# A change to a kernel

A Trainium2 kernel in raw Bass. Each change is traced through the code before it is run; then its result is given, and at the end why.

## The inputs

From the reference program:

~~~python
D_MODEL = 1024
BATCH = 1
SEQ = 1024
DEPTH = 1
DEC_BATCH = 8
DEC_SEQ = 4
PAST_LEN = 1024
PAGE_SIZE = 128
A_HEADS = 8
A_HD = 64
A_QK = 2 * A_HD
A_DV = 2 * A_HD
ROPE_THETA = 10000.0
Q_BLOCK = 128
B_HEADS = 8
B_DK = 128
B_DV = 128
CONV_W = 4
DN_CHUNK = 64
D_FF = 2816
NORM_EPS = 1e-6
A_Q_WIDTH = A_HEADS * A_QK
A_V_WIDTH = A_HEADS * A_DV
B_K_WIDTH = B_HEADS * B_DK
B_V_WIDTH = B_HEADS * B_DV
CONV_CH = 2 * B_K_WIDTH + B_V_WIDTH
IN_SPLITS = (A_Q_WIDTH, A_Q_WIDTH, A_V_WIDTH, CONV_CH, B_V_WIDTH, B_HEADS, B_HEADS, D_MODEL, D_MODEL)
D_IN = sum(IN_SPLITS)
kernel_name = "hybrid_diffattn_gdn_macaron_step"
~~~

The reference program's inputs, by name, type and shape:

~~~text
x_prompt: float32 [1, 1024, 1024]
x_sample: float32 [8, 4, 1024]
cache_k: float32 [1, 80, 128, 8, 128]
cache_v: float32 [1, 80, 128, 8, 128]
state_conv: float32 [1, 8, 3, 3072]
state_delta: float32 [1, 8, 8, 128, 128]
page_table: int32 [8, 8]
ffn1_pre_norm: float32 [1, 1024]
ffn1_w_in: float32 [1, 1024, 5632]
ffn1_w_out: float32 [1, 2816, 1024]
ffn1_post_norm: float32 [1, 1024]
mix_pre_norm: float32 [1, 1024]
w_in: float32 [1, 1024, 9232]
conv_w: float32 [1, 4, 3072]
lambda_q1: float32 [1, 64]
lambda_k1: float32 [1, 64]
lambda_q2: float32 [1, 64]
lambda_k2: float32 [1, 64]
attn_subln: float32 [1, 128]
a_log: float32 [1, 8]
dt_bias: float32 [1, 8]
delta_norm: float32 [1, 128]
w_a_out: float32 [1, 1024, 1024]
w_b_out: float32 [1, 1024, 1024]
w_o: float32 [1, 1024, 1024]
mix_post_norm: float32 [1, 1024]
ffn2_pre_norm: float32 [1, 1024]
ffn2_w_in: float32 [1, 1024, 5632]
ffn2_w_out: float32 [1, 2816, 1024]
ffn2_post_norm: float32 [1, 1024]
~~~

## The kernel

This version passes the check below. Parts that the changes do not touch are left out, as marked.

~~~python
from contextlib import ExitStack
import numpy as np
import concourse.bass as bass
from concourse import mybir
ALU = mybir.AluOpType
ACT = mybir.ActivationFunctionType
F32 = mybir.dt.float32
F32R = mybir.dt.float32r
I32 = mybir.dt.int32
AX = mybir.AxisListType
P = 128
D = 1024
KT = D // P
# ... lines 14 to 18 left out
CH = T // 3
# ... lines 20 to 46 left out
C_SAME = C_MNEW + NB * NS
C_EPS = C_SAME + NS
C_COS = C_EPS + 4
NCONST = C_COS
NROPE = 2 * T
def shape_constants():
# ... lines 53 to 74 left out
    c[:, C_EPS] = EPS
    c[:, C_EPS + 1] = 4.0 * EPS
# ... lines 77 to 108 left out
def attention_heads(nc, m, w_in, o_hi_dram, o_lo_dram, gates, k_prompt, v_prompt, k_sample, v_sample, cache_k, cache_v, page_table):
# ... lines 110 to 130 left out
        after = {6: (3, 4, 5, 6, 7), 3: (5, 6), 0: ()}[extra]
# ... lines 132 to 154 left out
    with ExitStack() as ctx:
        sem = semaphores(nc, ctx, "at_")
# ... lines 157 to 255 left out
        def _(act):
# ... lines 257 to 259 left out
            def take(h, par, g):
                u, c = divmod(g, 3)
                n, k, (kind, x) = unit_of(h, par, u)
                bank = bank_of(h, k, g)
                wait(act, proj_mm, 3 * n + c - 5)
                if kind in "qk":
# ... lines 266 to 271 left out
                    for q in range(4):
                        dst = rotx[32 * q:32 * q + 32, g % 2, :]
                        src = m.ps[32 * (q ^ 1):32 * (q ^ 1) + 32, bank, 0:CH]
                        ins = nc.scalar.mul(dst, src, HD ** -0.5 if kind == "q" else 1.0)
                        ins.then_inc(rot_done, 1)
                elif kind == "v":
                    if h is not None:
                        act.wait_ge(filled, NF * h + 6)
                    nc.scalar.copy(v_raw[:, cols(c)], m.ps[:, bank, 0:CH]).then_inc(v_raw_done, 1)
                else:
# ... lines 282 to 284 left out
                    nc.scalar.copy(gb[:, s, cols(c)], m.ps[:, bank, 0:CH]).then_inc(gate_taken, 1)
# ... lines 286 to 305 left out
            def head(h, par, more):
                fb, ab = NF * h + 6, NA * h + 3
                placed, tail = slots(h)
                def value(i):
# ... lines 310 to 317 left out
                    nc.scalar.activation(dst[:, i, :], m.ps[:, 6 + order[f] % 2, 0:P], ACT.Copy,
                                         scale=inv[:, i % 2, 0:1]).then_inc(moved_act, 1)
                    act.wait_ge(moved_act, ab + by_act[f] + 1)
                    nc.scalar.activation(o_sq[:, :], dst[:, i, :], ACT.Square, accum_out=sums[:, i:i + 1]).then_inc(scaled, 1)
                for i in range(TT + 1):
                    if i < TT:
                        for a in range(2):
# ... lines 325 to 329 left out
                            nc.scalar.activation(pr[:, i % 2, a, 0:(i + 1) * P],
                                                 m.ps[:, 2 + 2 * a:4 + 2 * a, :].rearrange("p b k -> p (b k)")[:, 0:(i + 1) * P],
                                                 ACT.Exp, bias=nmax[:, i % 2, a:a + 1],
# ... lines 333 to 338 left out
                if more:
                    rows(h + 1, 1 - par)
                    act.wait_ge(scaled, TT * h + TT)
                    nc.scalar.activation(o_ln[:, :], o_ss[:, 0, :], ACT.Ln, scale=1.0 / P, bias=m.cst[:, C_EPS:C_EPS + 1]).then_inc(out_ln, 1)
                    act.wait_ge(out_ln, h + 1)
                    nc.scalar.activation(o_rs[:, :], o_ln[:, :], ACT.Exp, scale=-0.5).then_inc(out_rstd, 1)
                if tail is not None:
                    take(h, par, tail)
                if more:
                    for n in range(2):
# ... lines 349 to 352 left out
                        nc.scalar.activation(o_hi[:, n * 512:(n + 1) * 512], m.ps[:, 6 + order[f] % 2, :], ACT.Copy,
                                             scale=subln[:, 0:1]).then_inc(out_hi, 1)
# ... lines 355 to 357 left out
        def _(dve):
            def rotate_odd(g):
# ... lines 360 to 364 left out
                nc.vector.tensor_tensor(qk[:, 0, u, cols(c)], rotx[:, 1, :], cosx[:, 1, :], ALU.add).then_inc(roped_odd, 1)
# ... lines 366 to 413 left out
            def head(h, par, more):
                fb, db = NF * h + 6, ND * h + 3
                placed, tail = slots(h)
                for i in range(TT + 1):
                    if i < TT:
                        for a in range(2):
# ... lines 420 to 422 left out
                            nc.vector.tensor_tensor(s[:, i * P:(i + 1) * P], s[:, i * P:(i + 1) * P], m.cst[:, C_CAUS:C_CAUS + P],
                                                    ALU.add).then_inc(masked, 1)
# ... lines 425 to 441 left out
                    if i < TT:
                        dve.wait_ge(exp_done, 2 * TT * h + 2 * i + 2)
                        wait(dve, scaled, TT * h + i - 1)
                        nc.vector.reciprocal(inv[:, i % 2, :], den[:, i % 2, :]).then_inc(inv_done, 1)
# ... lines 446 to 449 left out
                        nc.vector.scalar_tensor_tensor(out=pr[:, i % 2, 0, 0:(i + 1) * P], in0=pr[:, i % 2, 1, 0:(i + 1) * P],
                                                       scalar=ratio[:, i % 2:i % 2 + 1], in1=pr[:, i % 2, 0, 0:(i + 1) * P],
                                                       op0=ALU.mult, op1=ALU.add).then_inc(mixed, 1)
# ... lines 453 to 474 left out
        def _(pool):
# ... lines 476 to 479 left out
            def rotate(h, par, g):
# ... lines 481 to 489 left out
                nc.gpsimd.tensor_tensor(qk[:, par, u, cols(c)], rotx[:, g % 2, :], cosx[:, g % 2, :], ALU.add).then_inc(roped, 1)
# ... lines 491 to 532 left out
        def _(pe):
# ... lines 534 to 542 left out
            def group(h, par, g):
                u, c = divmod(g, 3)
                n, k, (kind, x) = unit_of(h, par, u)
                bank = bank_of(h, k, g)
# ... lines 547 to 559 left out
                for f in range(KT):
                    w = slice(f * P, (f + 1) * P)
                    for i, (a, b) in enumerate(((m.w_hi, m.p_hi), (m.w_hi, m.p_lo), (m.w_lo, m.p_hi))):
                        mm = nc.tensor.matmul(m.ps[:, bank, 0:CH], a[:, k, w], b[:, f, cols(c)],
# ... lines 564 to 660 left out
def attention_sample(nc, m, cache_k, cache_v, o_dram, w_in):
# ... lines 662 to 667 left out
    with ExitStack() as ctx:
        sem = semaphores(nc, ctx, "sa_", m.keys_in + m.vals_in + [m.last_gate, m.gates_in])
# ... lines 670 to 741 left out
        def _(act):
# ... lines 743 to 751 left out
            def exps(n):
                act.wait_ge(neg_max, n + 1)
                wait(act, combined, n - 1)
                nc.scalar.activation(pr[:, n % 2, 0:PAST], m.ps[:, 4:6, :].rearrange("p b k -> p (b k)"), ACT.Exp,
                                     bias=nmax[:, n % 2:n % 2 + 1], accum_out=den[:, 0:1]).then_inc(exp_done, 1)
                nc.scalar.activation(pr[:, n % 2, PAST:PAST + NS], sn[:, 0:NS], ACT.Exp, bias=nmax[:, n % 2:n % 2 + 1],
# ... lines 758 to 760 left out
            nc.scalar.activation(m.o_ss[:, 1, :], m.o_ss[:, 0, :], ACT.Ln, scale=1.0 / P, bias=m.cst[:, C_EPS:C_EPS + 1]).then_inc(head_ln, 1)
            act.wait_ge(head_ln, 1)
            nc.scalar.activation(m.o_ss[:, 2, :], m.o_ss[:, 1, :], ACT.Exp, scale=-0.5).then_inc(head_rs, 1)
# ... lines 764 to 788 left out
        def _(dve):
# ... lines 790 to 793 left out
            def maxima(n):
# ... lines 795 to 797 left out
                nc.vector.tensor_tensor(sn[:, 0:NS], m.ps[:, 7, 0:NS], m.cst[:, C_MNEW + b * NS:C_MNEW + (b + 1) * NS], ALU.add).then_inc(masked, 1)
# ... lines 799 to 807 left out
            def weights(n):
                dve.wait_ge(exp_done, 2 * n + 2)
                nc.vector.tensor_tensor(sn[:, NS + 1:NS + 2], den[:, 0:1], den[:, 1:2], ALU.add).then_inc(den_done, 1)
                dve.wait_ge(den_done, n + 1)
                nc.vector.reciprocal(inv[:, 0:1], sn[:, NS + 1:NS + 2]).then_inc(inv_done, 1)
# ... lines 813 to 952 left out
def delta_heads(nc, m, w_in, w_next, gc_dram, oa_hi_dram, oa_lo_dram, oa_dram, o_dram, state, conv_prompt, conv_sample, delta_prompt, delta_sample):
    with ExitStack() as ctx:
        sem = semaphores(nc, ctx, "dl_")
        s_sq, s_summed, s_log, s_scale, s_normed, s_gained, s_stored = (
            sem("row_" + n) for n in ("sq", "summed", "log", "scale", "normed", "gained", "stored"))
# ... lines 958 to 979 left out
        row_in, row_hi, row_lo, s_high, s_low = (sem("row_" + n) for n in ("in", "hi", "lo", "s_high", "s_low"))
# ... lines 981 to 1010 left out
        with ExitStack() as early:
            s_hi, s_lo = (early.enter_context(nc.sbuf_tensor("dl_rows_" + n, [P, H * NS], F32R)) for n in ("hi", "lo"))
# ... lines 1013 to 1136 left out
        def _(act):
# ... lines 1138 to 1140 left out
            def take(h, kind, c, weights=True):
                n, k = unit(h, kind)
                bank = (k + c) % 2
                act.wait_ge(proj_mm, 3 * n + c + 1)
                if last(h) and kind == "q":
# ... lines 1146 to 1149 left out
                    nc.scalar.copy(xc[:, 0, cols(c)], m.ps[:, bank, 0:CH]).then_inc(taken, 1)
                    nc.scalar.copy(m.p_hi[:, H - 1, cols(c)], xc[:, 1, cols(c)]).then_inc(row_hi, 1)
                elif last(h):
                    if kind == "z" and c == 0:
                        act.wait_ge(q_scaled, 2 * h + 2)
                    nc.scalar.copy(m.acc_early[:, {"z": KT - 1, "k": 0, "v": 1}[kind], cols(c)], m.ps[:, bank, 0:CH]).then_inc(taken, 1)
                elif kind == "z":
                    if c == 0:
                        wait(act, out_done, 16 * h)
                    nc.scalar.activation(zs[:, cols(c)], m.ps[:, bank, 0:CH], ACT.Silu).then_inc(taken, 1)
                else:
# ... lines 1161 to 1164 left out
                    if c < 2:
                        nc.scalar.copy(xc[:, u, 3 + c * CH:3 + (c + 1) * CH], m.ps[:, bank, 0:CH]).then_inc(taken, 1)
                    else:
                        nc.scalar.copy(xc[:, u, 3 + 2 * CH:3 + LP], m.ps[:, bank, 0:LP - 2 * CH])
                        nc.scalar.copy(sample_cols(xc[:, u, :])[:, :, 3:7],
                                       m.ps[:, bank, LP - 2 * CH:CH].rearrange("p (b l) -> p b l", l=LS)).then_inc(taken, 1)
# ... lines 1171 to 1177 left out
            def first():
# ... lines 1179 to 1182 left out
                nc.scalar.activation(g_lg, g_lg, ACT.Ln, bias=m.cst[0:H, C_ONE:C_ONE + 1]).then_inc(g_logged, 1)
                act.wait_ge(s_summed, 1)
                nc.scalar.activation(rows_log, m.ps[:, 5, 0:H * NS], ACT.Ln, scale=1.0 / P, bias=m.cst[:, C_EPS:C_EPS + 1]).then_inc(s_log, 1)
# ... lines 1186 to 1201 left out
                nc.scalar.activation(rows_scale, rows_log, ACT.Exp, scale=-0.5).then_inc(s_scale, 1)
# ... lines 1203 to 1208 left out
            def out_root(h):
                act.wait_ge(o_eps, h + 1)
                nc.scalar.activation(ssq[:, 3, :, 1], ssq[:, 3, :, 0], ACT.Sqrt, scale=1.0 / P).then_inc(o_root, 1)
            def head(h):
# ... lines 1213 to 1242 left out
                nc.scalar.activation(ssq[:, 1, :, 1], ssq[:, 0, :, 1], ACT.Sqrt, bias=m.cst[:, C_EPS:C_EPS + 1]).then_inc(rooted, 1)
# ... lines 1244 to 1328 left out
        def _(dve):
# ... lines 1330 to 1346 left out
            def product(x, u, i):
                wgt = m.convw[:, bass.ds(x + u * H, 1), :].rearrange("p o w -> p (o w)")
                dve.wait_ge(conv_done, 12 * x + 4 * u + i)
                nc.vector.scalar_tensor_tensor(out=cs[:, u, 0:CO], in0=xc[:, u, i:i + CO], scalar=wgt[:, i:i + 1], in1=cs[:, u, 0:CO],
                                               op0=ALU.mult, op1=ALU.add).then_inc(conv_done, 1)
# ... lines 1352 to 1359 left out
            def row_norm(x, h):
                a, b = 4 * x, 4 * x + PARTS[x][0]
                if x == 0:
                    dve.wait_ge(o_root, h + 1)
                    nc.vector.reciprocal(ssq[:, 3, :, 1], ssq[:, 3, :, 1]).then_inc(o_rs, 1)
# ... lines 1365 to 1374 left out
            def first():
# ... lines 1376 to 1381 left out
                nc.vector.tensor_scalar(g_x[0:H, :].rearrange("p (c t) -> p c t", c=3), m.ps[0:H, 2:5, 0:CH], m.alog[0:H, 1:2], None, ALU.add).then_inc(g_shifted, 1)
# ... lines 1383 to 1385 left out
                nc.vector.scalar_tensor_tensor(out=g_na, in0=g_x[0:H, :], scalar=0.0, in1=g_lg, op0=ALU.max, op1=ALU.add).then_inc(g_soft, 1)
# ... lines 1387 to 1422 left out
            def head(h):
                more = not last(h)
                inner = not (isinstance(h, int) and h == 0)
                def sums(x):
                    a, b = 4 * x, 4 * x + PARTS[x][0]
                    dve.wait_ge(squared, 3 * h + x + 1)
                    nc.vector.tensor_reduce(ssq[:, 0, a:b, :], sqs[:, a:b, :, :], AX.X, ALU.add).then_inc(sum_sq, 1)
                def scale_columns():
                    dve.wait_ge(sum_sq, 3 * h + 3)
                    nc.vector.tensor_scalar(sc[:, QE, :], ssq[:, 0, :, 0], EPS * P * P, EPS * EPS * P * P, ALU.mult, ALU.add)
                    dve.wait_ge(staged, h + 1)
                    dve.wait_ge(rooted, h + 1)
                    nc.vector.reciprocal(sc[:, RS, :], ssq[:, 1, :, 1]).then_inc(scales, 1)
# ... lines 1436 to 1543 left out
                for t in range(TT):
# ... lines 1545 to 1548 left out
                    else:
                        dve.wait_ge(s_done, TT * h + t)
                        dve.wait_ge(o_mm, TT * h + t + 1)
                        nc.vector.scalar_tensor_tensor(out=st[:, :], in0=st[:, :], scalar=col[:, K_EGT, t:t + 1],
                                                       in1=m.ps[:, 6, 0:P],
                                                       op0=ALU.mult, op1=ALU.add).then_inc(s_done, 1)
# ... lines 1555 to 1559 left out
                    if t in (3, 5):
# ... lines 1561 to 1563 left out
                        nc.vector.tensor_tensor(sts[:, 4 * g:4 * g + 4, :], sts[:, 4 * g:4 * g + 4, :], bank4(3 + 4 * g, 4, P), ALU.add).then_inc(s_done_s, 1)
# ... lines 1565 to 1585 left out
                nc.vector.tensor_tensor(ssq[:, 3, :, 0], ssq[:, 3, :, 0], sc[:, QE, :], ALU.add).then_inc(o_eps, 1)
# ... lines 1587 to 1657 left out
        def _(pe):
# ... lines 1659 to 1662 left out
            def piece(h, kind, c, i=0, of=1):
# ... lines 1664 to 1669 left out
                lo, hi = len(terms) * i // of, len(terms) * (i + 1) // of
                for j in range(lo, hi):
# ... lines 1672 to 1913 left out
def ffn_units(nc, m, sem, w_in, w_out, d_hid, first_hi, first_lo, x, t_val, t_hi, t_lo, pair_mem, hid_hi, hid_lo, gb, rstd, pre, spans, acc, staged):
# ... lines 1915 to 1929 left out
    e.y_squared, e.y_copied, e.y_pooled, e.y_summed, e.y_logged, e.y_rooted = (
        sem(n) for n in ("y_squared", "y_copied", "y_pooled", "y_summed", "y_logged", "y_rooted"))
    e.y_normed, e.h_resid = sem("y_normed"), sem("h_resid")
    win = w_in.rearrange("o (f p) n -> p (o f) n", p=P)
    wout = w_out.rearrange("o (t p) n -> p (o t) n", p=P)
    HALF = KT // 2
# ... lines 1936 to 1939 left out
    WIDE = max(hi - lo for lo, hi in spans)
# ... lines 1941 to 1975 left out
    def y_scaled(act):
        for f in range(HALF):
            nc.scalar.activation(t_val[:, N4, f, :], x_quarter(1, 1, f), ACT.Copy, scale=gain(1, f)).then_inc(e.y2, 1)
# ... lines 1979 to 1991 left out
    def t_high(act):
# ... lines 1993 to 1998 left out
        for f in range(HALF):
            act.wait_ge(e.d1, f + 1)
            nc.scalar.activation(t_hi[:, T1, f, :], t_val[:, T1, f, :], ACT.Copy, scale=gain(0, f)).then_inc(e.t_split, 1)
# ... lines 2002 to 2101 left out
    def load_hid(sp, n):
        c, k = divmod(n, FT)
        lo, hi = spans[c]
# ... lines 2105 to 2111 left out
        sp.dma_start(staged(c, n % 4)[:, 0:hi - lo], d_hid[k, :, lo:hi]).then_inc(e.hid_full[n % 4], 16)
    def hid_high(act, n):
        c, k = divmod(n, FT)
        lo, hi = spans[c]
# ... lines 2116 to 2120 left out
        nc.scalar.copy(hid_hi[:, k, 0:hi - lo], staged(c, n % 4)[:, 0:hi - lo]).then_inc(e.hid_hi, 1)
    def hid_low(dve, n):
        c, k = divmod(n, FT)
        lo, hi = spans[c]
        dve.wait_ge(e.hid_hi, n + 1)
        nc.vector.tensor_tensor(hid_lo[:, k, 0:hi - lo], staged(c, n % 4)[:, 0:hi - lo], hid_hi[:, k, 0:hi - lo].bitcast(F32),
# ... lines 2127 to 2167 left out
    def scalar(act, t_free, during):
# ... lines 2169 to 2174 left out
        for t in range(2, FT):
            s = 7 * (t - 2)
            bank = 2 * (t % 2)
# ... lines 2178 to 2182 left out
            nc.scalar.copy(tmp[:, 2, :].rearrange("p (b n) -> p b n", b=2), m.ps[:, bank:bank + 2, 0:HB]).then_inc(e.p1, 1)
# ... lines 2184 to 2212 left out
    def scaled(out, bank, c):
        return nc.vector.tensor_tensor(out[:, cols(c)], m.ps[:, bank, 0:CH], rstd[:, cols(c)], ALU.mult)
# ... lines 2215 to 2240 left out
    def vector(dve, scale_in, between, during):
# ... lines 2242 to 2255 left out
        for t in range(2, FT):
# ... lines 2257 to 2274 left out
            nc.vector.tensor_tensor(u2, b, two(tmp[:, 2, :]), ALU.add).then_inc(e.u2, 1)
# ... lines 2276 to 2279 left out
            nc.vector.tensor_tensor(u3, c, u2, ALU.add).then_inc(e.u3, 1)
# ... lines 2281 to 2284 left out
            nc.vector.tensor_tensor(up[1], d, u3, ALU.add).then_inc(e.up_sum, 1)
# ... lines 2286 to 2294 left out
            nc.vector.tensor_tensor(up[0], c, u2, ALU.add).then_inc(e.up_sum, 1)
# ... lines 2296 to 2300 left out
            nc.vector.tensor_tensor(g[1], d, u2, ALU.add).then_inc(e.gate_sum, 1)
# ... lines 2302 to 2323 left out
    def gpsimd(pool, x_dead):
        t_differences(pool)
        x_dead()
        for t in range(2, FT):
# ... lines 2328 to 2335 left out
            nc.gpsimd.tensor_tensor(s_buf[:, 0, :], r[:, 1, 0:512], r[:, 1, 512:1024], ALU.add).then_inc(e.s_made, 1)
# ... lines 2337 to 2343 left out
    def product(pe, t, i):
# ... lines 2345 to 2348 left out
        bank = (own, 2 - own, 4, 6, own, 4, 6)[i]
# ... lines 2350 to 2380 left out
        for n in range(2):
            for f in range(HALF):
# ... lines 2383 to 2391 left out
                for q, (lo, y) in enumerate(((False, y_hi), (False, y_lo), (True, y_hi))):
                    mm = nc.tensor.matmul(m.ps[:, bank + n, 0:HB], w_slot(s, lo)[:, w], y, start=(i < 4 and f == 0 and q == 0),
                                          stop=((i >= 4 or i == 1) and f == HALF - 1 and q == 2), skip_group_check=True)
        mm.then_inc(e.up_mm, 1)
    def out_step(pe, h, o, k):
        u = h * FT + k
        c = h // 2
        lo, hi = spans[c]
        bank = 4 * (h % 2) + o
        for n, (low_part, y) in enumerate(((False, hid_hi), (False, hid_lo), (True, hid_hi))):
            mm = nc.tensor.matmul(m.ps[:, bank, 0:hi - lo], unit_slot(u, low_part)[:, o * P:(o + 1) * P], y[:, k, 0:hi - lo],
# ... lines 2403 to 2445 left out
    def result(j):
        c, o = divmod(j, KT)
        lo, hi = spans[c]
        return m.ps[:, o, 0:hi - lo], acc[:, o, 0:hi - lo]
    def total(c):
        lo, hi = spans[c]
        return flat[:, 0:hi - lo]
    def ring(c, o):
        lo, hi = spans[c]
        k = 1 + (o - 1) % 4
        return flat[:, k * WIDE:k * WIDE + hi - lo]
    def square(act, j):
        c, o = divmod(j, KT)
        act.wait_ge(e.out_mm, output_done(j))
        if o == 0:
            wait(act, e.y_normed, KT * c)
        elif o <= 4:
            wait(act, e.y_pooled, 7 * c)
        else:
            act.wait_ge(e.y_pooled, 7 * c + o - 4)
        nc.scalar.activation(ring(c, o) if o else total(c), result(j)[0], ACT.Square).then_inc(e.y_squared, 1)
    def copy_out(dve, j):
        dve.wait_ge(e.y_squared, j + 1)
        e.acc_free(dve, j)
        nc.vector.tensor_copy(result(j)[1], result(j)[0]).then_inc(e.y_copied, 1)
    def sum_pool(pool, c):
        for o in range(1, 8 if c < 2 else 4):
            pool.wait_ge(e.y_squared, KT * c + o + 1)
            if o > 1:
                pool.wait_ge(e.y_pooled, 7 * c + o - 1)
            nc.gpsimd.tensor_tensor(total(c), total(c), ring(c, o), ALU.add).then_inc(e.y_pooled, 1)
    def sum_y(pe, c, bank):
        lo, hi = spans[c]
        mean = m.cst[:, C_MEAN:C_MEAN + P]
        if c < 2:
            pe.wait_ge(e.y_copied, KT * c + bank + 1)
            pe.wait_ge(e.y_pooled, 7 * c + 7)
            nc.tensor.matmul(m.ps[:, bank, 0:hi - lo], mean, total(c), start=True, stop=True).then_inc(e.y_summed, 1)
        else:
            pe.wait_ge(e.y_pooled, 17)
            nc.tensor.matmul(m.ps[:, bank, 0:hi - lo], mean, total(c), start=True, stop=False)
            for o in range(4, KT):
                pe.wait_ge(e.y_squared, KT * c + o + 1)
                mm = nc.tensor.matmul(m.ps[:, bank, 0:hi - lo], mean, ring(c, o), start=False, stop=(o == KT - 1))
            mm.then_inc(e.y_summed, 1)
# ... lines 2491 to 2502 stand in the diff
                                       op0=ALU.mult, op1=ALU.mult).then_inc(e.y_normed, 1)
    e.load_first, e.load_second, e.high, e.high_first, e.low, e.low_first, e.first_chunk = load_first, load_second, high, high_first, low, low_first, first_chunk
    e.y_scaled, e.t_values = y_scaled, t_values
    e.sum_pool, e.sum_y, e.root_y, e.norm = sum_pool, sum_y, root_y, norm
    e.sync, e.scalar, e.vector, e.gpsimd, e.tensor = sync, scalar, vector, gpsimd, tensor
    return e
def tokens_ffn(nc, m, keep, x_prompt, x_sample, gains, subln, dnorm, lams, a_log, dt_bias, state_conv, conv_w, w_in, w_out, d_resid, d_x, d_hid, w_next):
    with ExitStack() as ctx:
        sem = semaphores(nc, ctx, "f1_")
        place = lambda to, n, s, d=F32: to.enter_context(nc.sbuf_tensor("f1_" + n, s, d))
        ident_in, const_in, gain_in, lam_in, conv_in, alog_in = (
            sem(n) for n in ("ident_in", "const_in", "gain_in", "lam_in", "conv_in", "alog_in"))
        row_in = [sem(f"row_in{i}") for i in range(TT + 1)]
        gain_turned, conv_turned, lam_spread, turned, moved = (sem(n) for n in ("gain_turned", "conv_turned", "lam_spread", "turned", "moved"))
        gain_there, conv_there, lam_s, lam_e, lam_f, lam_there, alog_exp = (
            sem(n) for n in ("gain_there", "conv_there", "lam_s", "lam_e", "lam_f", "lam_there", "alog_exp"))
        x_hi, x_lo, squared, halved, summed, logged, rooted = (
            sem(n) for n in ("x_hi", "x_lo", "squared", "halved", "summed", "logged", "rooted"))
        h_squared, h_pooled, h_summed, h_logged, h_rooted, u_done, u_hi, u_lo, qk_mm = (
            sem(n) for n in ("h_squared", "h_pooled", "h_summed", "h_logged", "h_rooted", "u", "u_hi", "u_lo", "qk_mm"))
        spilled, next_in, next_hi, next_lo = sem("spilled"), [sem(f"next_in{n}") for n in range(3)], sem("next_hi"), sem("next_lo")
        x_spilled, res_in = sem("x_spilled"), sem("res_in")
        HALF = KT // 2
        NG, NR, CT = 6 * KT + 2, NB * (CW - 1), CONV_CH // P
        KIND = HALF * (T // 2)
        with ExitStack() as early:
            pair_mem = (place(early, "s", [P, 4, 512]), place(early, "ex_hi", [P, 2, 512], F32R), place(early, "ex_lo", [P, 2, 512], F32R),
                        place(early, "raw_odd", [P, 2, D]), place(early, "tmp", [P, 3, T // 2]))
        with ExitStack() as early:
            place(early, "s_again", [P, 4, 512])
            acc, res, u_ring = place(early, "acc", [P, KT, CH]), place(early, "res", [P, KT, CH]), place(early, "u_ring", [P, 2, CH])
        m.resid = place(ctx, "resid", [P, KT, T])
# ... lines 2535 to 2562 left out
        e = ffn_units(nc, m, sem, w_in, w_out, d_hid, m.w_hi, m.w_lo, m.resid, t_val, t_hi, t_lo, pair_mem, hid_hi, hid_lo, gb[:, :, :], rstd, 0,
                      [(c * CH, (c + 1) * CH) for c in range(3)], acc, staged)
# ... lines 2565 to 2571 left out
        def _(sp):
# ... lines 2573 to 2597 left out
            sp.dma_start(d_x, m.resid[:, :, :]).then_inc(x_spilled, 16)
            def res_load(c):
# ... lines 2600 to 2604 left out
                sp.dma_start(res[:, :, :], d_x[:, :, cols(c)]).then_inc(res_in, 16)
            def res_spill(c):
                sp.wait_ge(e.h_resid, 2 * c + 2)
                sp.dma_start(d_resid[:, :, cols(c)], res[:, :, :]).then_inc(spilled, 16)
# ... lines 2609 to 2626 left out
        def _(act):
# ... lines 2628 to 2637 left out
            def split(c):
                act.wait_ge(gain_there, 1)
                act.wait_ge(moved, tiles_of(c))
                for f in range(KT):
                    nc.scalar.activation(m.p_hi[:, f, cols(c)], m.resid[:, f, cols(c)], ACT.Copy, scale=m.gain[:, f:f + 1]).then_inc(x_hi, 1)
            def square(c):
                for a in range(2):
                    nc.scalar.activation(squares(c, a), m.resid[:, HALF * a:HALF * (a + 1), cols(c)], ACT.Square).then_inc(squared, 1)
            def log(c):
                act.wait_ge(summed, c + 1)
                nc.scalar.activation(rstd[:, cols(c)], m.ps[:, 6 + (c + 1) % 2, 0:CH], ACT.Ln, scale=1.0, bias=m.cst[:, C_EPS:C_EPS + 1]).then_inc(logged, 1)
            def root(c):
                act.wait_ge(logged, c + 1)
                nc.scalar.activation(rstd[:, cols(c)], rstd[:, cols(c)], ACT.Exp, scale=-0.5).then_inc(rooted, 1)
# ... lines 2652 to 2672 left out
            def h_square(c):
                for a in range(2):
                    act.wait_ge(e.h_resid, 2 * c + a + 1)
                    f = slice(HALF * a, HALF * (a + 1))
                    nc.scalar.activation(acc[:, f, :], res[:, f, :], ACT.Square).then_inc(h_squared, 1)
            def h_root(c):
                act.wait_ge(h_summed, c + 1)
                nc.scalar.activation(h_total, m.ps[:, 5, 0:CH], ACT.Ln, scale=1.0, bias=m.cst[:, C_EPS:C_EPS + 1]).then_inc(h_logged, 1)
                act.wait_ge(h_logged, c + 1)
                nc.scalar.activation(h_total, h_total, ACT.Exp, scale=-0.5).then_inc(h_rooted, 1)
# ... lines 2683 to 2685 left out
            def high_last_u(a):
                act.wait_ge(u_done, KT * 2 + HALF * (a + 1))
                f = slice(HALF * a, HALF * (a + 1))
                nc.scalar.copy(m.p_hi[:, f, cols(2)], acc[:, f, :]).then_inc(u_hi, 1)
# ... lines 2690 to 2722 left out
        def _(dve):
            def move(i):
# ... lines 2725 to 2727 left out
                nc.vector.tensor_copy(m.resid[:, :, i * P:i * P + n],
                                      m.ps[:, k:k + 2, :].rearrange("p b (f t) -> p (b f) t", t=P)[:, :, 0:n]).then_inc(moved, 1)
            def split(c):
                for f in range(KT):
                    dve.wait_ge(x_hi, KT * c + f + 1)
                    nc.vector.scalar_tensor_tensor(out=m.p_lo[:, f, cols(c)], in0=m.resid[:, f, cols(c)], scalar=m.gain[:, f:f + 1],
# ... lines 2734 to 2738 left out
            nc.vector.tensor_reduce(lrow[0:1, 6, 0:2], lrow[0:1, 4:6, :], AX.X, ALU.add).then_inc(lam_s, 1)
# ... lines 2740 to 2742 left out
            nc.vector.scalar_tensor_tensor(out=lrow[0:1, 7, 2:3], in0=lrow[0:1, 7, 0:1], scalar=LAM_INIT,
                                           in1=lrow[0:1, 7, 1:2], op0=ALU.add, op1=ALU.subtract).then_inc(lam_f, 1)
# ... lines 2745 to 2769 left out
            nc.vector.scalar_tensor_tensor(out=m.comb[:, :], in0=m.cst[:, C_MINUS:C_MINUS + 16], scalar=m.lam[:, 1:2],
                                           in1=m.cst[:, C_POS:C_POS + 16], op0=ALU.mult, op1=ALU.add).then_inc(lam_there, 1)
# ... lines 2772 to 2774 left out
            def resid(c, a):
                dve.wait_ge(e.y_normed, KT * c + HALF * (a + 1))
                dve.wait_ge(res_in, 16 * (c + 1))
                f = slice(HALF * a, HALF * (a + 1))
                nc.vector.tensor_tensor(res[:, f, :], res[:, f, :], acc[:, f, :], ALU.add).then_inc(e.h_resid, 1)
            def scale_u(c, f):
                dve.wait_ge(h_rooted, c + 1)
                wait(dve, u_lo, KT * c + f - 1)
                nc.vector.scalar_tensor_tensor(out=u_ring[:, f % 2, :], in0=res[:, f, :], scalar=m.gain[:, PRE + f:PRE + f + 1],
# ... lines 2784 to 2787 left out
            def scale_last_u(f):
                if f == 0:
                    dve.wait_ge(h_rooted, 3)
                nc.vector.scalar_tensor_tensor(out=acc[:, f, :], in0=res[:, f, :], scalar=m.gain[:, PRE + f:PRE + f + 1],
                                               in1=h_total, op0=ALU.mult, op1=ALU.mult).then_inc(u_done, 1)
            def low_last_u(a):
                dve.wait_ge(u_hi, 2 * KT + a + 1)
                f = slice(HALF * a, HALF * (a + 1))
                nc.vector.tensor_tensor(m.p_lo[:, f, cols(2)], acc[:, f, :], m.p_hi[:, f, cols(2)].bitcast(F32), ALU.subtract).then_inc(u_lo, 1)
            def low_next(n):
                dve.wait_ge(next_hi, n + 1)
                dst, hi = (next_w_lo[:, n, :], next_w_hi[:, n, :]) if n < 2 else (m.w_lo[:, 0, :], m.w_hi[:, 0, :])
                src = m.plain[:, n // 2, :, 2 * CH + n % 2 * P:2 * CH + n % 2 * P + P]
                nc.vector.tensor_tensor(dst.rearrange("p (f n) -> p f n", n=P), src, hi.bitcast(F32).rearrange("p (f n) -> p f n", n=P),
                                        ALU.subtract).then_inc(next_lo, 1)
            def during(h, k):
                c = h // 2 - 1
                if h in (2, 4):
# ... lines 2806 to 2808 left out
                    elif k in (12, 13):
                        resid(c, k - 12)
# ... lines 2811 to 2826 left out
            for a in range(2):
                for f in range(HALF * a, HALF * (a + 1)):
                    e.norm(dve, 2, f, POST)
                resid(2, a)
# ... lines 2831 to 2836 left out
        def _(pool):
            for c in range(3):
                pool.wait_ge(squared, 2 * c + 2)
                nc.gpsimd.tensor_tensor(squares(c, 0), squares(c, 0), squares(c, 1), ALU.add).then_inc(halved, 1)
# ... lines 2841 to 2843 left out
            def h_pool(c):
                pair = HALF // 2
                for a in range(2):
                    f = HALF * a
                    pool.wait_ge(h_squared, 2 * c + a + 1)
                    nc.gpsimd.tensor_tensor(acc[:, f:f + pair, :], acc[:, f:f + pair, :], acc[:, f + pair:f + HALF, :], ALU.add).then_inc(h_pooled, 1)
                pool.wait_ge(h_pooled, 3 * c + 2)
                nc.gpsimd.tensor_tensor(acc[:, 0:pair, :], acc[:, 0:pair, :], acc[:, HALF:HALF + pair, :], ALU.add).then_inc(h_pooled, 1)
# ... lines 2852 to 2857 left out
        def _(pe):
# ... lines 2859 to 2911 left out
            def sum_h(c):
                pe.wait_ge(h_pooled, 3 * c + 3)
                pe.wait_ge(e.y_copied, KT * c + 6)
                for f in range(2):
                    mm = nc.tensor.matmul(m.ps[:, 5, 0:CH], m.cst[:, C_MEAN:C_MEAN + P], acc[:, f, :], start=(f == 0), stop=(f == 1))
                mm.then_inc(h_summed, 1)
            def sum_last_h(a):
                pe.wait_ge(h_squared, 4 + a + 1)
                for f in range(HALF * a, HALF * (a + 1)):
                    mm = nc.tensor.matmul(m.ps[:, 5, 0:CH], m.cst[:, C_MEAN:C_MEAN + P], acc[:, f, :], start=(f == 0), stop=(f == KT - 1))
# ... lines 2922 to 2938 left out
                    elif k == 18:
                        sum_h(h // 2 - 1)
            def bank_free(h, o):
                if h in (3, 5) and o == 0:
                    pe.wait_ge(e.y_logged, (h - 1) // 2)
                elif h in (3, 5) and o == 1:
                    pe.wait_ge(h_logged, (h - 1) // 2)
            e.tensor(pe, during, bank_free)
            pe.wait_ge(e.y_copied, 20)
            e.sum_y(pe, 2, 2)
            pe.wait_ge(e.y_copied, 24)
            next_unit(0, 0)
            next_unit(0, 1)
            sum_last_h(0)
            next_unit(1, 0)
            sum_last_h(1)
            next_unit(1, 1)
            pe.wait_ge(e.y_logged, 3)
            next_unit(2, 0)
            pe.wait_ge(h_logged, 3)
            next_unit(2, 1)
def outputs_ffn(nc, m, keep, w_a, w_b, w_o, gates, ob_dram, d_resid, d_hid, w_in, w_out, y_prompt, y_sample):
    with ExitStack() as ctx:
        sem = semaphores(nc, ctx, "op_", [m.last_states])
        place = lambda to, n, s, d=F32: to.enter_context(nc.sbuf_tensor("op_" + n, s, d))
        raw_full, gate_in = [sem("raw_in0"), sem("raw_in1")], [sem("gate_in0"), sem("gate_in1")]
        BUFS = 4
        ob_in = [sem(f"ob_in{k}") for k in range(BUFS)]
        hi_done, lo_done, prod, taken, moved, opened, scaled = (sem(n) for n in ("o_hi", "o_lo", "prod", "taken", "moved", "opened", "scaled"))
        ob_hi, ob_lo, merged_hi, merged_lo = (sem(n) for n in ("ob_hi", "ob_lo", "merged_hi", "merged_lo"))
        squared, pooled, summed, logged, rooted = (sem(n) for n in ("squared", "pooled", "summed", "logged", "rooted"))
        normed, added, x_hi, x_lo = (sem(n) for n in ("normed", "added", "x_hi", "x_lo"))
# ... lines 2971 to 2976 stand in the diff
        SPANS = [(0, 3 * P), (3 * P, 6 * P), (6 * P, T)]
        with ExitStack() as early:
            q_hi, q_lo = place(early, "q_hi", [P, KT, T], F32R), place(early, "q_lo", [P, KT, T], F32R)
        with ExitStack() as early:
            first_hi, first_lo = place(early, "first_hi", [P, 2, D], F32R), place(early, "first_lo", [P, 2, D], F32R)
            sq_mid, sq_last = place(early, "sq_mid", [P, 2, HALF, CH]), place(early, "sq_last", [P, HALF, CH])
            place(early, "sq_gap", [P, 4 * KIND - 4 * D - 3 * HALF * CH])
            stage, sq_first, sq_last_half = place(early, "stage", [P, 3, HALF, CH]), place(early, "sq_first", [P, 2, HALF, CH]), place(early, "sq_last_half", [P, HALF, CH])
        with ExitStack() as early:
            place(early, "t_hi_again", [P, 4 * KIND])
            t_val = place(early, "t_val", [P, 4, HALF, T // 2])
        with ExitStack() as early:
            hid_hi, hid_lo = place(early, "hid_hi", [P, FT, 3 * P], F32R), place(early, "hid_lo", [P, FT, 3 * P], F32R)
        t_hi, t_lo = place(ctx, "t_hi", [P, 4, HALF, T // 2], F32R), place(ctx, "t_lo", [P, 4, HALF, T // 2], F32R)
        gb = place(ctx, "gb", [P, 2, T])
        pair_mem, acc = m.pair_mem, m.acc_chunk
        def h_squares(c, a):
            if c == 2:
                return (sq_last, sq_last_half)[a][:, :, :]
            return (sq_first, sq_mid)[c][:, a, :, :]
        other_half = m.plain[:, 0, :, :].rearrange("p f t -> p (f t)")
        res = other_half[:, HALF * T:HALF * T + KT * 3 * P].rearrange("p (f t) -> p f t", f=KT)
        def staged_hid(c, k):
            return m.plain[:, 0, k, 0:3 * P] if c == 0 else m.plain[:, 0, k, T - 3 * P:T]
        sums, sq_even = gb[:, 0, :], gb[:, 1, :]
        spare = m.cst[:, C_TRI:C_TRI + T]
        e = ffn_units(nc, m, sem, w_in, w_out, d_hid, first_hi, first_lo, m.acc, t_val, t_hi, t_lo, pair_mem, hid_hi, hid_lo, gb[:, :, :], spare, 4 * KT,
                      SPANS, acc, staged_hid)
        block = ctx.enter_context(nc.Block())
        yp = y_prompt.rearrange("o (t p) d -> (o t) p d", p=P)
        ident = m.cst[:, C_ID:C_ID + P]
        lows = m.plain[:, 1, :, :].rearrange("p f t -> p (f t)")
# ... lines 3009 to 3020 left out
        def staged(j):
            return m.fin_rows[:, :, :].rearrange("p t d -> p (t d)")[:, 0:T] if j == KT - 1 else m.acc[:, DONE + (j if j < BUFS else j - 3), :]
# ... lines 3023 to 3029 left out
        def _(sp):
# ... lines 3031 to 3046 left out
            def spill(c):
                sp.wait_ge(added, 2 * c + 2)
                sp.dma_start(d_resid[:, :, cols(c)], m.acc[:, :, cols(c)]).then_inc(spilled, 16)
# ... lines 3050 to 3078 left out
            def res_load(c):
                lo, hi = SPANS[c]
                if c == 0:
                    sp.wait_ge(e.y_copied, 1)
                else:
                    sp.wait_ge(e.h_resid, 2 * c)
                sp.dma_start(res[:, :, 0:hi - lo], d_resid[:, :, lo:hi]).then_inc(res_in, 16)
# ... lines 3086 to 3104 left out
        def _(act):
# ... lines 3106 to 3114 left out
            def merge(f):
                act.wait_ge(taken, 3 * (KT + f) + 3)
                nc.scalar.copy(m.p_hi[:, f, :], m.acc[:, f, :]).then_inc(merged_hi, 1)
            def empty(n, c):
                act.wait_ge(prod, made(n, c))
                act.wait_ge(merged_lo, n - 2 * KT + 1)
                nc.scalar.copy(m.acc[:, n % KT, cols(c)], m.ps[:, 3 * (n % 2) + c, 0:CH]).then_inc(moved, 1)
            def square(n):
# ... lines 3123 to 3125 left out
                nc.scalar.activation(sums if n == 2 * KT else sq_even, m.acc[:, n % KT, :], ACT.Square).then_inc(squared, 1)
            def square_last(n, c):
                act.wait_ge(moved, made(n, c) - MOVED)
                act.wait_ge(pooled, 5)
                nc.scalar.activation((sq_even if n == A else spare)[:, cols(c)], m.acc[:, n % KT, cols(c)], ACT.Square).then_inc(squared, 1)
            def root(k):
                act.wait_ge(summed, k + 1)
                dst = (sums if k < 3 else spare)[:, cols(k % 3)]
                nc.scalar.activation(dst, m.ps[:, 6 + k % 2, 0:CH], ACT.Ln, scale=1.0, bias=m.cst[:, C_EPS:C_EPS + 1]).then_inc(logged, 1)
                act.wait_ge(logged, k + 1)
                nc.scalar.activation(dst, dst, ACT.Exp, scale=-0.5).then_inc(rooted, 1)
            def split(c, f):
                act.wait_ge(added, 2 * c + f // HALF + 1)
                nc.scalar.activation(m.p_hi[:, f, cols(c)], m.acc[:, f, cols(c)], ACT.Copy, scale=m.gain[:, PRE + f:PRE + f + 1]).then_inc(x_hi, 1)
            def h_square(c):
                for a in range(2):
                    nc.scalar.activation(h_squares(c, a), m.acc[:, HALF * a:HALF * (a + 1), cols(c)], ACT.Square).then_inc(h_squared, 1)
            nc.scalar.activation(m.fin_ssq[:, 3, :, 1], m.fin_ssq[:, 3, :, 0], ACT.Sqrt, scale=1.0 / P).then_inc(fin_root, 1)
# ... lines 3144 to 3227 left out
        def _(dve):
# ... lines 3229 to 3236 left out
            def merge(f):
                dve.wait_ge(merged_hi, f + 1)
                nc.vector.tensor_tensor(m.p_lo[:, f, :], m.acc[:, f, :], m.p_hi[:, f, :].bitcast(F32), ALU.subtract).then_inc(merged_lo, 1)
# ... lines 3240 to 3245 left out
            nc.vector.reciprocal(m.fin_ssq[:, 3, :, 1], m.fin_ssq[:, 3, :, 1]).then_inc(fin_scale, 1)
            dve.wait_ge(fin_scale, 1)
            nc.vector.tensor_tensor(m.fin_rows[:, :, :], m.fin_rows[:, :, :], m.fin_ssq[:, 3, :, 1:2].to_broadcast([P, TT + 1, P]), ALU.mult).then_inc(fin_normed, 1)
            def open_done(n):
                dve.wait_ge(opened, n + 1)
                dst = m.acc[:, row_of_unit(n), :]
# ... lines 3252 to 3261 left out
            for n in range(DONE, A):
# ... lines 3263 to 3272 left out
                for c in range(3):
                    bank = m.ps[:, 3 * (n % 2) + c, 0:CH]
                    dst = m.acc[:, row_of_unit(n), cols(c)]
# ... lines 3276 to 3279 left out
                    if n < KT:
                        nc.vector.tensor_tensor(dst, bank, g, ALU.mult).then_inc(taken, 1)
                    elif n < 2 * KT:
                        nc.vector.tensor_tensor(g, bank, g, ALU.mult).then_inc(scaled, 1)
                        dve.wait_ge(scaled, 3 * (n - KT) + c + 1)
                        nc.vector.tensor_tensor(dst, dst, g, ALU.add).then_inc(taken, 1)
                low(n + 2)
            def norm(c):
                dve.wait_ge(rooted, c + 1)
                for f in range(KT):
                    x = m.acc[:, f, cols(c)]
                    nc.vector.scalar_tensor_tensor(out=x, in0=x, scalar=m.gain[:, POST + f:POST + f + 1], in1=sums[:, cols(c)],
                                                   op0=ALU.mult, op1=ALU.mult).then_inc(normed, 1)
                for a in range(2):
# ... lines 3294 to 3296 left out
                    x = m.acc[:, HALF * a:HALF * (a + 1), cols(c)]
                    nc.vector.tensor_tensor(x, x, stage[:, j % 3, :, :], ALU.add).then_inc(added, 1)
            def split(c):
                for f in range(KT):
                    dve.wait_ge(x_hi, KT * c + f + 1)
                    nc.vector.scalar_tensor_tensor(out=m.p_lo[:, f, cols(c)], in0=m.acc[:, f, cols(c)], scalar=m.gain[:, PRE + f:PRE + f + 1],
                                                   in1=m.p_hi[:, f, cols(c)].bitcast(F32), op0=ALU.mult, op1=ALU.subtract).then_inc(x_lo, 1)
            e.low_first(0)
            norm(0)
            e.low_first(1)
            split(0)
            norm(1)
            split(1)
            norm(2)
            e.low(2, 0)
            split(2)
            e.low(3, 1)
            def rooted_chunk(c):
                e.t_values(dve, c)
                dve.wait_ge(rooted, 3 + c + 1)
            def resid(c, a):
                lo, hi = SPANS[c]
                dve.wait_ge(e.y_normed, KT * c + HALF * (a + 1))
                dve.wait_ge(res_in, 16 * (c + 1))
                f = slice(HALF * a, HALF * (a + 1))
                x = acc[:, f, 0:hi - lo]
                nc.vector.tensor_tensor(x, x, res[:, f, 0:hi - lo], ALU.add).then_inc(e.h_resid, 1)
            def during(h, k):
                c = h // 2 - 1
                if h in (2, 4):
                    if 8 <= k < 12:
                        e.norm(dve, c, 2 * (k - 8), 5 * KT)
                        e.norm(dve, c, 2 * (k - 8) + 1, 5 * KT)
                    elif k in (12, 13):
                        resid(c, k - 12)
            def acc_free(dve, j):
                if j % KT == 0:
                    wait(dve, turned, 3 * (j // KT))
            e.acc_free = acc_free
            e.vector(dve, rooted_chunk, lambda: e.t_values(dve, HALF - 1), during)
# ... lines 3337 to 3343 stand in the diff
        @block.gpsimd
        def _(pool):
            def halve(c):
                pool.wait_ge(h_squared, 2 * c + 2)
                nc.gpsimd.tensor_tensor(h_squares(c, 0), h_squares(c, 0), h_squares(c, 1), ALU.add).then_inc(halved, 1)
            for n in range(2 * KT + 1, A):
                pool.wait_ge(squared, n - 2 * KT + 1)
                if n > 2 * KT + 1:
                    pool.wait_ge(pooled, n - 2 * KT - 1)
                nc.gpsimd.tensor_tensor(sums, sums, sq_even, ALU.add).then_inc(pooled, 1)
            for c in range(3):
                pool.wait_ge(squared, 6 + 2 * c + 1)
                pool.wait_ge(pooled, 5)
                nc.gpsimd.tensor_tensor(sums[:, cols(c)], sums[:, cols(c)], sq_even[:, cols(c)], ALU.add).then_inc(pooled, 1)
            halve(1)
# ... lines 3359 to 3364 stand in the diff
        def _(pe):
            def unit(n, c):
                k = n % 2
                xh, xl = (q_hi, q_lo) if n // KT == 1 else (m.p_hi, m.p_lo)
                if n in (2 * KT, 2 * KT + 1):
                    pe.wait_ge(taken, 3 * (n - 2) + c + 1)
                elif n >= 2 * KT:
                    pe.wait_ge(moved, made(n - 2, c) - MOVED)
                elif n >= DONE + 2:
                    pe.wait_ge(taken, 3 * (n - 2) + c + 1)
                for f in range(KT):
                    if n == 2 * KT and c == 0:
                        pe.wait_ge(merged_lo, f + 1)
                    for j, (a, x) in enumerate(((m.w_hi, xh), (m.w_hi, xl), (m.w_lo, xh))):
                        mm = nc.tensor.matmul(m.ps[:, 3 * k + c, 0:CH], a[:, k, f * P:(f + 1) * P], x[:, f, cols(c)],
                                              start=(f == 0 and j == 0), stop=(f == KT - 1 and j == 2))
                mm.then_inc(prod, 1)
            def sum_post(c):
                pe.wait_ge(pooled, 5 + c + 1)
                pe.wait_ge(squared, 6 + 2 * c + 2)
                wait(pe, logged, c - 1)
                mean = m.cst[:, C_MEAN:C_MEAN + P]
                nc.tensor.matmul(m.ps[:, 6 + c % 2, 0:CH], mean, sums[:, cols(c)], start=True, stop=False)
                nc.tensor.matmul(m.ps[:, 6 + c % 2, 0:CH], mean, spare[:, cols(c)], start=False, stop=True).then_inc(summed, 1)
            def sum_pre(c):
                pe.wait_ge(logged, c + 2)
                if c == 0:
                    pe.wait_ge(h_squared, 2)
                else:
                    pe.wait_ge(halved, c)
                n = KT if c == 0 else HALF
                for f in range(n):
                    mm = nc.tensor.matmul(m.ps[:, 6 + (c + 1) % 2, 0:CH], m.cst[:, C_MEAN:C_MEAN + P], h_squares(c, f // HALF)[:, f % HALF, :],
                                          start=(f == 0), stop=(f == n - 1))
# ... lines 3399 to 3439 left out
            def turn_half(i, a):
                c = min(i // 3, 2)
                lo = i * P - SPANS[c][0]
                n = P if i < TT else NS
                for f in range(HALF):
                    mm = nc.tensor.transpose(m.ps[0:n, pair(i) + a, f * P:(f + 1) * P], acc[:, HALF * a + f, lo:lo + n], ident)
                return mm
            def turn(i):
                if i % 3 == 0:
                    pe.wait_ge(e.h_resid, 2 * (i // 3) + 2)
                    pe.wait_ge(e.y_copied, KT * (i // 3) + KT)
                elif i % 3 == 1:
                    pe.wait_ge(e.y_logged, i // 3 + 1)
                else:
                    pe.wait_ge(row_act, i - 1)
                turn_half(i, 0)
                turn_half(i, 1).then_inc(turned, 1)
            def during(h, k):
                if h in (2, 4):
                    c = h // 2 - 1
                    if k == 5:
                        e.sum_y(pe, c, 4)
                    elif k == 17:
                        turn(3 * c)
                    elif k == 18:
                        turn(3 * c + 1)
                    elif k == 21:
                        turn(3 * c + 2)
            def bank_free(h, o):
                if h in (3, 5):
                    pe.wait_ge(row_act, 3 * ((h - 1) // 2) - (1 if o < 2 else 0))
            e.tensor(pe, during, bank_free)
            pe.wait_ge(e.y_copied, 20)
# ... lines 3473 to 3479 stand in the diff
                        mm.then_inc(turned, 1)
def program(nc, io):
    with ExitStack() as ctx:
        def sb(name, shape, dt=F32, to=ctx):
            return to.enter_context(nc.sbuf_tensor(name, shape, dt))
        m = Memory()
        m.d_const, m.d_rope = io["c_const"], io["c_rope"]
        d_resid = nc.dram_tensor("d_resid", (P, KT, T), F32, kind="Internal").ap()
        d_x = nc.dram_tensor("d_x", (P, KT, T), F32, kind="Internal").ap()
        d_hid = nc.dram_tensor("d_hid", (FT, P, T), F32, kind="Internal").ap()
        d_gates = nc.dram_tensor("d_gates", (2 * KT, P, T), F32, kind="Internal").ap()
        d_oa = nc.dram_tensor("d_oa", (P, T), F32, kind="Internal").ap()
        d_oa_hi = nc.dram_tensor("d_oa_hi", (H, P, T), F32, kind="Internal").ap()
        d_oa_lo = nc.dram_tensor("d_oa_lo", (H, P, T), F32, kind="Internal").ap()
        d_gc = nc.dram_tensor("d_gc", (H, T), F32, kind="Internal").ap()
        d_ob = nc.dram_tensor("d_ob", (H, P, T), F32, kind="Internal").ap()
        m.cst = sb("cst", [P, NCONST])
        m.gain = sb("gain", [P, 6 * KT + 2])
        m.cst8 = sb("conv_state", [P, CONV_CH // P, NB * (CW - 1)])
        m.convw = sb("conv_weight", [P, CONV_CH // P, CW])
        m.alog = sb("alog", [H, 4])
        m.lam = sb("lam", [P, 2])
        m.comb = sb("comb", [P, 16])
        with ExitStack() as early:
            m.plain = sb("plain", [P, 2, KT, T], to=early)
        m.p_hi = sb("p_hi", [P, KT, T], F32R)
        m.p_lo = sb("p_lo", [P, KT, T], F32R)
        m.w_raw = sb("w_raw", [P, 2, D])
        with ExitStack() as early:
            m.second = sb("second", [P, NPAGE, H // 2 * P], to=early)
        m.w_hi = sb("w_hi", [P, 2, D], F32R)
        m.w_lo = sb("w_lo", [P, 2, D], F32R)
        m.ps = ctx.enter_context(nc.psum_tensor("ps", [P, 8, 512], F32))
# ... lines 3513 to 3555 left out
        m.acc = m.acc_early
# ... lines 3557 to 3582 left out
~~~

## The check

Each version is built for the chip and then run in the instruction-level simulator with its race detector on. The run must end, and the outputs must be finite and agree with the reference within bounds. A version can fail by a data race, a semaphore race, a deadlock, NaN or inf, wrong values, a read of memory that it has not written, or a refusal by the build. The simulator fills memory that was never written with NaN and refuses most reads of bytes that still belong to an earlier tile.

## Change 1, to the kernel above

~~~diff
--- before.py
+++ after.py
@@ -2491,12 +2491,18 @@
     def root_y(act, c, bank):
         lo, hi = spans[c]
         act.wait_ge(e.y_summed, c + 1)
+        if c == 2:
+            nc.scalar.activation(total(c), m.ps[:, bank, 0:hi - lo], ACT.Sqrt, scale=4.0, bias=m.cst[:, C_EPS + 1:C_EPS + 2]).then_inc(e.y_logged, 1)
+            return
         nc.scalar.activation(total(c), m.ps[:, bank, 0:hi - lo], ACT.Ln, scale=4.0, bias=m.cst[:, C_EPS + 1:C_EPS + 2]).then_inc(e.y_logged, 1)
         act.wait_ge(e.y_logged, c + 1)
         nc.scalar.activation(total(c), total(c), ACT.Exp, scale=-0.5).then_inc(e.y_rooted, 1)
     def norm(dve, c, f, post):
         y = result(KT * c + f)[1]
         if f == 0:
+            if c == 2:
+                dve.wait_ge(e.y_logged, c + 1)
+                nc.vector.reciprocal(total(c), total(c)).then_inc(e.y_rooted, 1)
             dve.wait_ge(e.y_rooted, c + 1)
             dve.wait_ge(e.y_copied, KT * c + KT)
         nc.vector.scalar_tensor_tensor(out=y, in0=y, scalar=m.gain[:, post + f:post + f + 1], in1=total(c),
@@ -2971,6 +2977,7 @@
         h_squared, halved, spilled, res_in = (sem(n) for n in ("h_squared", "halved", "spilled", "res_in"))
         turned, row_act, row_dve, stored = (sem(n) for n in ("turned", "row_act", "row_dve", "stored"))
         stage_in = [sem(f"stage_in{k}") for k in range(3)]
+        last_resid = sem("last_resid")
         fin_root, fin_scale, fin_normed, fin_turned, fin_gated = (sem("fin_" + n) for n in ("root", "scale", "normed", "turned", "gated"))
         HALF = KT // 2
         KIND = HALF * (T // 2)
@@ -3337,7 +3344,7 @@
             for a in range(2):
                 for f in range(HALF * a, HALF * (a + 1)):
                     e.norm(dve, 2, f, 5 * KT)
-                resid(2, a)
+            resid(2, 1)
             dst, src = row_out(7)
             dve.wait_ge(turned, 8)
             nc.vector.tensor_copy(dst, src).then_inc(row_dve, 1)
@@ -3359,6 +3366,11 @@
             halve(2)
             pool.wait_ge(summed, 4)
             e.gpsimd(pool, lambda: pool.wait_ge(spilled, 48))
+            lo, hi = SPANS[2]
+            pool.wait_ge(e.y_normed, KT * 2 + HALF)
+            pool.wait_ge(res_in, 48)
+            x = acc[:, 0:HALF, 0:hi - lo]
+            nc.gpsimd.tensor_tensor(x, x, res[:, 0:HALF, 0:hi - lo], ALU.add).then_inc(last_resid, 1)
             for c in range(3):
                 e.sum_pool(pool, c)
         @block.tensor
@@ -3473,7 +3485,10 @@
             e.sum_y(pe, 2, 0)
             pe.wait_ge(e.y_copied, 24)
             for a in range(2):
-                pe.wait_ge(e.h_resid, 5 + a)
+                if a == 0:
+                    pe.wait_ge(last_resid, 1)
+                else:
+                    pe.wait_ge(e.h_resid, 5)
                 for i in range(6, TT + 1):
                     mm = turn_half(i, a)
                     if a == 1:
~~~

### Trace

1. The hunks, in order.
 - `root_y`: for c == 2, ACT writes `total(2)` with Sqrt instead of Ln, increments `y_logged` and returns. The shared `ffn_units` serves both `tokens_ffn` and `outputs_ffn`.
 - `norm`: for c == 2 and f == 0, DVE waits on `y_logged`, inverts `total(2)` in place and increments `y_rooted`.
 - New semaphore `last_resid` in `outputs_ffn`.
 - DVE tail: `resid(2, a)` for both halves becomes one `resid(2, 1)` after the loop.
 - Pool: after `e.gpsimd(...)` and before the `sum_pool` loop, waits on `y_normed` and `res_in`, then an add over `acc[:, 0:HALF, 0:hi - lo]` that increments `last_resid`.
 - PE tail: a == 0 waits `last_resid` 1, and a == 1 waits `h_resid` 5.

2. Values of `root_y`. The old path gives exp(-0.5·ln(4x + b)) with b = `4.0 * EPS`. The new path gives sqrt(4x + b) and then its reciprocal, which is the same quantity. The bias column is `C_EPS + 1`, written by `c[:, C_EPS + 1] = 4.0 * EPS`. The operand is a PSUM read by ACT and the output is SBUF fp32, both legal. Sqrt with a bias is already used in `head` of `delta_heads`. The Trainium skill's ScalarE page measures Sqrt error at most 58 ULP in [1,2), so the precision is not a suspicion of size. The values close.

3. Is `total(2)` ordered between ACT and DVE? ACT: `act.wait_ge(e.y_summed, c + 1)` is 3, then Sqrt, then `y_logged` goes to 3. DVE: `dve.wait_ge(e.y_logged, c + 1)` is 3, then reciprocal, `y_rooted` goes to 3, then `dve.wait_ge(e.y_rooted, c + 1)` is 3. Even the same-engine read after write has its semaphore. PE's reads of `total(2)` as the moving operand ended before `y_summed` reached 3, since matmuls complete in program order and the last one carries the increment. Closed.

4. Does `y_rooted`, now incremented by two engines, race? ACT makes values 1 and 2 (c = 0, 1). DVE makes value 3. DVE has already passed `y_rooted` >= 2 in `norm(…, 1, 0, …)` before it reaches c = 2, so ACT's second increment has landed before DVE's. The waits for 1 and 2 can therefore be met only by ACT. Users of `y_rooted` in omitted lines are not visible. The printed lines close it.

5. Does `y_logged` still mean "bank read"? In `tokens_ffn`, `pe.wait_ge(e.y_logged, 3)` stands before `next_unit(2, 0)`. The Sqrt is the reader of PSUM bank 2 and it carries that increment. Closed. In `tokens_ffn` the Pool order is not altered, so that phase does not lose anything it waits for.

6. DVE tail in `outputs_ffn`. For a = 0, `norm` runs f = 0..3, then for a = 1, f = 4..7, so `y_normed` reaches 24. `resid(2, 1)` waits `y_normed` >= 16 + 8 = 24 and `res_in` >= 48, and raises `h_resid` from 4 to 5 (two each from c = 0 and c = 1). PE waits 5 for a == 1. The count agrees.

7. The Pool add, taken alone. SPANS[2] is (6P, T), hi - lo = T - 768. Both inputs and the output are SBUF fp32, legal for GpSimd. The half written is f = 0..3. DVE's `resid(2, 1)` touches f = 4..7 and DVE's norms of f = 4..7 are disjoint from it. `y_normed` >= 20 orders the four norms of f = 0..3 before it. `res_in` >= 48 orders the third load. PE's wait on `last_resid` orders the transposes of the first half. The data ordering of this add closes.

8. Where does the add stand on the Pool queue, and what must precede `y_normed` >= 20? The Pool program is now:
 - `e.gpsimd(pool, lambda: pool.wait_ge(spilled, 48))`, whose printed body makes differences and the per-t sums over t in range(2, FT);
 - `pool.wait_ge(e.y_normed, KT * 2 + HALF)`, that is 20;
 - `pool.wait_ge(res_in, 48)` and the add;
 - `for c in range(3): e.sum_pool(pool, c)`.
 The wait for 20 is thus before all three calls of `sum_pool`.

9. Chain for c = 0. `y_normed` is incremented only by `norm`, at the end of its `scalar_tensor_tensor`. The first `norm` of chunk 0 waits `y_rooted` >= 1. That comes from `root_y(act, 0, …)`, which waits `y_summed` >= 1. That comes from `sum_y(pe, 0, 4)`, called in `during` at h = 2, k = 5, which has `pe.wait_ge(e.y_pooled, 7 * c + 7)`, that is 7. `y_pooled` is incremented only in `sum_pool`: seven times for c = 0, seven for c = 1, three for c = 2 (17, matching `pe.wait_ge(e.y_pooled, 17)`). At the new wait `y_pooled` is 0.

10. Could `y_normed` come from elsewhere, or could `e.gpsimd` already run `sum_pool`? The middle of `gpsimd` is partly omitted, but the kernel calls the three sums explicitly after it, and the counts 7, 14 and 17 are exactly one set of calls. A second set would overrun those waits. `e.sum_pool` is exported separately for this reason. Could the Pool pass its wait because the queue runs ahead? No: the Pool instruction stream is one program in order, and a semaphore wait holds the instructions behind it.

11. The stall spreads. Pool waits for `y_normed` 20 while it holds 0. PE stops in `sum_y(pe, 0, 4)` at `y_pooled` 7. ACT can square o = 0..4 of chunk 0, since `wait(act, e.y_pooled, 0)` is trivial, but o = 5 needs `y_pooled` >= 1, so `y_squared` stops at 5. DVE's `copy_out` for j = 5 needs `y_squared` 6. PE, ACT and DVE therefore all stall behind `y_pooled`. This happens on every schedule.

12. `res_in` has the same root: `res_load(1)` waits `h_resid` >= 2, which needs `resid(0, …)` and so `y_normed`. It adds a second blocked condition but no separate fault.

13. Weighing. The Sqrt path, the shared `y_rooted`, the tail counts and the memory ordering of the new add all close. The placement of the new Pool wait before `sum_pool(0)` makes a cycle: Pool waits for norms, norms for roots, roots for sums, sums for Pool. No printed data or semaphore race comes earlier. The forecast is a deadlock in the last feed-forward phase.

Verdict before the run: it deadlocks (chance of passing: 2 in 100).

### Result

The version deadlocked.

~~~text
DeadlockException: Deadlock detected!
simulate(): machine quiescent with 17 timeline(s) still parked — deadlock:
  core 0 I-28132: parked on SemWait { wait: SyncWait { sync_type: semaphore, id: 184, ant_name: Some("op_out_lo"), wait_mode: sem_ge_imm, wait_value: Some(49), wait_reg: None }, receive_overhead_ns: 0 }
  core 0 I-29571: parked on SemWait { wait: SyncWait { sync_type: semaphore, id: 194, ant_name: Some("op_y_pooled"), wait_mode: sem_ge_imm, wait_value: Some(1), wait_reg: None }, receive_overhead_ns: 8 }
  core 0 I-31559: parked on SemWait { wait: SyncWait { sync_type: semaphore, id: 192, ant_name: Some("op_y_squared"), wait_mode: sem_ge_imm, wait_value: Some(6), wait_reg: None }, receive_overhead_ns: 7 }
[cut]
~~~

## Trying a fix

Steps 8 to 11 found it. `op_y_pooled` at 1 is `square` with o = 5; `op_y_squared` at 6 is `copy_out` with j = 5. `op_out_lo` at 49 likely stalls downstream, and Pool's own line is cut. All three `sum_pool` calls must precede Pool's wait for `y_normed` 20.

~~~diff
--- before.py
+++ after.py
@@ -3367,4 +3367,6 @@
             pool.wait_ge(summed, 4)
             e.gpsimd(pool, lambda: pool.wait_ge(spilled, 48))
+            for c in range(3):
+                e.sum_pool(pool, c)
             lo, hi = SPANS[2]
             pool.wait_ge(e.y_normed, KT * 2 + HALF)
@@ -3372,6 +3374,4 @@
             x = acc[:, 0:HALF, 0:hi - lo]
             nc.gpsimd.tensor_tensor(x, x, res[:, 0:HALF, 0:hi - lo], ALU.add).then_inc(last_resid, 1)
-            for c in range(3):
-                e.sum_pool(pool, c)
         @block.tensor
         def _(pe):
~~~

Pool now brings `y_pooled` to 17 before it waits for a norm, so the chain through `sum_y`, `root_y` and `norm` can reach `y_normed` 20. `res_load(2)` needs only `h_resid` 4, which DVE supplies. Increments 21 to 24 of `y_normed` follow the counted ones on DVE, and the two halves of `acc` are disjoint. The remaining risk is a left-out user of `h_resid` 6 or `y_rooted`, which the deadlock may have hidden; it looks small. Chance of passing: 87 in 100.

The patched version passed the check.

The pass confirms that the moved `sum_pool` loop lets the Pool wait be met, and that the counts, the Sqrt path and the halved residual hold together in the simulator; the patched version was not run on a chip. The patch cures the cycle, keeps every part of the change, and adds no order beyond the Pool queue's own. The tries guessed at left-out lines for `op_out_lo`; the run does not settle which line waits on it.

## Why change 1 failed

The rule that decides comes from the code: a wait holds everything behind it in its engine's program, so it must not need work that stands later there. Before the change DVE made both residual additions behind its own norms, and no wait on `y_normed` stood before the `sum_pool` loop on Pool. A chip would hang too, since the semaphore can never reach 20; the Trainium skill's page on debugging hangs names unsatisfiable semaphore waits as a cause.

The trace in hindsight. The forecast was right. Steps 8 and 9 decided it, and step 11 predicted how far ACT and DVE would get. Its place for PE is unconfirmed: unit `h * FT + k` is 48 at h = 2, k = 4, so if `op_out_lo` counts units, PE stopped before k = 5 and never reached `sum_y(pe, 0, 4)`. The cycle stands either way, since chunk 0's norms still need that sum. Step 10 rested partly on the omitted middle of `gpsimd`; the parked wait for the first `y_pooled` increment confirms that no `sum_pool` addition had completed. Step 4 left unseen users of `y_rooted` open. The patched version keeps the Sqrt path, the shared `y_rooted`, the `last_resid` handover and the split residual, so its simulator pass settles those doubts for the check, not for the chip. Step 12 named the blocked `res_in` as a consequence, and the patched version keeps that wait behind the sums.

To carry over. When work for the last chunk is moved to another engine, follow its new wait back through the producers and check that none needs an instruction standing later on that same queue, earlier chunks' sums included.
